# A change to a kernel

A Trainium2 kernel in raw Bass. Each change is traced through the code before it is run; then its result is given, and at the end why.

## The inputs

From the reference program:

~~~python
D_MODEL = 1024
BATCH = 1
SEQ = 1024
DEPTH = 1
GRID_W = 64
N_MIXERS = 3
HEAD_DIM = 64
D_FF = 4 * D_MODEL
D_PLE = 256
NA_HEADS = D_MODEL // HEAD_DIM
NA_KH_MAX = 8
NA_KW = 16
GQA_HEADS = D_MODEL // HEAD_DIM
GQA_KV_HEADS = GQA_HEADS // 4
GQA_GROUP = GQA_HEADS // GQA_KV_HEADS
Q_BLOCK = 128
ROPE_THETA = 10000.0
ML_HEADS = 8
ML_DV = D_MODEL // ML_HEADS
ML_DQK = ML_DV // 2
ML_CHUNK = 64
N_A = (DEPTH + N_MIXERS - 1) // N_MIXERS
N_B = (DEPTH + N_MIXERS - 2) // N_MIXERS
N_C = DEPTH // N_MIXERS
DN_ALPHA = (2 * DEPTH) ** 0.25
DN_BETA = (8 * DEPTH) ** -0.25
EPS = 1e-6
kernel_name = 'hybrid_natten_gqa_mlstm_encoder'
~~~

The reference program's inputs, by name, type and shape:

~~~text
x: float32 [1, 1024, 1024]
p: float32 [1, 1, 1024, 256]
na_w_qkv: float32 [1, 1024, 3072]
na_rpb: float32 [1, 16, 15, 31]
na_w_o: float32 [1, 1024, 1024]
gq_w_qkv: float32 [0, 1024, 1536]
gq_q_norm: float32 [0, 64]
gq_k_norm: float32 [0, 64]
gq_w_o: float32 [0, 1024, 1024]
ml_w_in: float32 [0, 1024, 3104]
ml_b_gates: float32 [0, 32]
ml_norm_g: float32 [0, 1024]
ml_w_o: float32 [0, 1024, 1024]
ln1_g: float32 [1, 1024]
ln1_b: float32 [1, 1024]
w_ff1: float32 [1, 1024, 4096]
w_ff2: float32 [1, 4096, 1024]
ln2_g: float32 [1, 1024]
ln2_b: float32 [1, 1024]
w_ple_gate: float32 [1, 1024, 1024]
w_ple_proj: float32 [1, 256, 1024]
~~~

## The kernel

This version passes the check below. Parts that the changes do not touch are left out, as marked.

~~~python
from contextlib import ExitStack
import numpy as np
import concourse.bass as bass
from concourse import mybir
P = 128
D = 1024
T = 1024
HEAD = 64
HEADS = D // HEAD
PAIRS = HEADS // 2
GRID_W = 64
ROWS = T // GRID_W
KH, KW = 8, 16
GC = 8
GROUPS = T // P
KC = D // P
HALF = 512
# ... lines 18 to 29 left out
K_, Q_ = range(2)
W_COLUMN = {K_: D, Q_: 0}
# ... lines 32 to 36 left out
GROUP_MMS = KC * len(PASSES)
PAIR_GROUPS = 4
FILL = PAIR_GROUPS * GROUP_MMS
STEP_FILL = FILL // UNITS
LAG = 2
# ... lines 42 to 47 stand in the diff
QUARTER = GROUPS // 2
AHEAD_GROUPS = ((K_, 0, 2), (K_, 1, 3), (Q_, 0, 0))
AHEAD_PRODUCTS = GROUP_MMS * len(AHEAD_GROUPS)
KC2 = KC // 2
W_HIGHS, W_LOWS = 2, 4
HIGH_STEP = {K_: (13, 16), Q_: (5 + UNITS, 8 + UNITS)}
LOW_STEP = {K_: (14, 15, 17, 18), Q_: (6 + UNITS, 7 + UNITS, 9 + UNITS, 10 + UNITS)}
# ... lines 55 to 64 left out
LN_LOAD_STEP = (11, 13)
# ... lines 66 to 99 left out
def pieces_at(steps, g):
    return [(kind, jn, i) for jn in range(1, PAIRS) for kind in steps for i, step in enumerate(steps[kind])
# ... lines 102 to 109 left out
def build_program(nc, x, p, w_qkv, rpb, w_o, ln1_g, ln1_b, w_ff1, w_ff2, ln2_g, ln2_b, w_gate, w_proj, mask, out):
    with ExitStack() as ctx:
        S = Shared()
        S.raw_at = aligned(nc.sbuf_base)
        S.raw = ctx.enter_context(nc.sbuf_tensor("weight_raw", [P, 4, D], F32))
        S.ident = ctx.enter_context(nc.sbuf_tensor("identity", [P, P], F32))
        S.act_at = aligned(nc.sbuf_base)
        S.act = [ctx.enter_context(nc.sbuf_tensor(f"act_T_{n}", [P, KC, T], F32R)) for n in ("hi", "lo")]
        S.free_at = aligned(nc.sbuf_base)
        KB = 1024
        S.x1_tile = nc.alloc_sbuf_tensor_at("x1_tile", [P, 2, D], F32, offset=S.free_at + 96 * KB)
        S.gate_w = [[nc.alloc_sbuf_tensor_at(f"gate_w_{n}{i}", [P, D], F32R, offset=S.free_at + place * KB)
                     for i, place in enumerate(places)]
                    for n, places in (("hi", (80, 88, 64, 68)), ("lo", (84, 92, 76, 72)))]
        S.ps = [ctx.enter_context(nc.psum_tensor(f"bank{i}", [P, HALF], F32)) for i in range(8)]
        S.oT = nc.dram_tensor("attention_T", [PAIRS, P, T], F32).ap()
        S.v_parts = nc.dram_tensor("v_parts", [PAIRS, P, GROUPS, 2, 2, HEAD], F32)
        S.rpb_rows = nc.dram_tensor("rpb_rows", [GC, HEADS, DR, 3 * GC], F32).ap()
        S.k_first = nc.dram_tensor("first_k", [2, P, T], F32)
        S.q_first = nc.dram_tensor("first_q", [2, P, HALF], F32)
        S.rpb_stored = ctx.enter_context(nc.semaphore("rpb_rows_stored_and_mask_in"))
        S.raw_in, S.wo_in, S.ff_in = ([ctx.enter_context(nc.semaphore(f"{n}_raw_in{i}")) for i in range(4)]
                                      for n in ("qkv", "w_o", "mlp"))
        S.x1 = nc.dram_tensor("x_after_attention", [GROUPS, P, D], F32).ap()
        S.x1T = nc.dram_tensor("x1_transposed", [2, 2, P, KC // 2, HALF], F32).ap()
        S.gated = nc.dram_tensor("gate", [GROUPS, P, D], F32).ap()
        S.embedded = nc.dram_tensor("ple_embedding", [GROUPS, P, D], F32).ap()
        S.y0 = nc.dram_tensor("residual_and_ple", [GROUPS, P, D], F32).ap()
        S.hid = nc.dram_tensor("hidden_combinations", [len(PRODUCTS), UNITS1, P, HALF], F32).ap()
        S.out_stored = ctx.enter_context(nc.semaphore("out_stored"))
        S.embed_stored = [ctx.enter_context(nc.semaphore(f"embed_stored{i}")) for i in range(3)]
        S.wo_hi, S.wo_lo = (ctx.enter_context(nc.semaphore(f"{m}_then_w_o_{n}_done"))
                            for m, n in (("v_operand_sums", "hi"), ("v_block_summed", "lo")))
        S.x1_stored = [ctx.enter_context(nc.semaphore(f"x1_stored{i}")) for i in range(2)]
        S.x11 = nc.alloc_sbuf_tensor_at("x1_T_B11", [P, KC // 2, HALF], F32, offset=S.free_at + 56 * KB)[:, :, :]
        S.whole = [nc.alloc_sbuf_tensor_at(f"x1_T_whole{q}", [P, KC // 2, P], F32, offset=at)[:, :, :]
                   for q, at in enumerate((S.free_at + 120 * KB, S.free_at + 124 * KB - 128))]
        S.x1T_stored = ctx.enter_context(nc.semaphore("x1_T_stored"))
        S.y_full, S.y_free, S.x1_ready, S.x1_turned, S.x1_copied, S.x1_lo, S.gate_hi, S.gate_lo = (
            ctx.enter_context(nc.semaphore(n)) for n in ("y_full", "y_free", "x1_ready", "x1_turned", "x1_T_copied",
                                                         "x1_T_lo_done", "gate_w_hi_done", "gate_w_lo_done"))
        S.block = ctx.enter_context(nc.Block())
# ... lines 152 to 157 left out
def qkv_chunk(w_qkv, kind, offset):
    return bass.AP(w_qkv.tensor, w_qkv.offset + W_COLUMN[kind] + offset, [[3 * D, P], [P * 3 * D, KC], [1, P]])
# ... lines 160 to 172 left out
def load_rows(sp, S, slot, a, row, rows=1, cols=D, column=0):
# ... lines 174 to 228 left out
def broadcast_row(a):
    return bass.AP(a.tensor, a.offset, [[0, P], [1, D]])
# ... lines 231 to 238 left out
def layer_norm_finish(nc, dve, row, mv, gain, shift, chain, at, deviation, count, ready):
# ... lines 240 to 242 left out
    dve.wait_ge(deviation, count)
    nc.vector.reciprocal(mv[:, 4:5], mv[:, 3:4]).then_inc(chain, 1)
    dve.wait_ge(chain, at + 6)
    for h in range(2):
        cols = slice(h * HALF, (h + 1) * HALF)
        part = row[:, cols].rearrange("p (k t) -> p k t", t=P)
        nc.vector.scalar_tensor_tensor(out=part, in0=part, scalar=mv[:, 4:5], in1=shift[:, h * KC // 2:(h + 1) * KC // 2, :],
                                       op0=ALU.mult, op1=ALU.add).then_inc(ready, 1)
def attention(nc, S, x, w_qkv, rpb, mask, w_o, p, w_proj, ln_g, ln_b, w_gate):
    with ExitStack() as ctx:
        def sb(name, shape, dt=F32):
            return ctx.enter_context(nc.sbuf_tensor(name, shape, dt))
        def sem(name):
            return ctx.enter_context(nc.semaphore(name))
        pair_places = [aligned(nc.sbuf_base)]
        q_at = pair_places[0]
        q_st = sb("q_hi_lo", [P, 2, 2, T], F32R)
        k_st = []
        for n in ("hi", "lo"):
            pair_places.append(aligned(nc.sbuf_base))
            k_st.append(sb(f"k_{n}_twice", [P, 2, 2, T], F32R))
        second_at = [place + 2 * 4 * T for place in pair_places]
        embed_at = aligned(nc.sbuf_base)
        embed_out_tile = sb("embedding_place", [P, T])
        v_at = aligned(nc.sbuf_base)
        v_cat = sb("v_hi_lo", [P, 2, GROUPS, 2, 2, HEAD], F32R)
# ... lines 269 to 280 left out
        prob_at = aligned(nc.sbuf_base)
        prob = sb("probabilities", [P, 4, NB])
        pT = [sb(f"prob_T_{n}", [P, 4, NB], F32R) for n in ("hi", "lo")]
        o_low_at = aligned(nc.sbuf_base)
        o_low = sb("out_low_part", [P, 2, HALF])
        o_st = sb("out_T", [P, T])
# ... lines 287 to 297 left out
        k_doubled = sem("k_doubled")
        v_full = sem("v_full")
        v_hi = sem("v_hi_done")
        v_lo = sem("v_lo_done")
# ... lines 302 to 308 left out
        v_stored = ple_in = [sem(f"v_stored_then_ple_raw_in{i}") for i in range(V_COUNTS)]
# ... lines 310 to 325 left out
        o_lo = sem("attention_lo_done")
        y_full, y_free = S.y_full, S.y_free
        chain = sem("ln1_chain")
        deviation = sem("ln1_deviation")
# ... lines 330 to 335 stand in the diff
        x_turned = sem("x_turned")
        x_hi = sem("x_hi_done")
        x_lo = sem("x_lo_done")
        x3_sum = w_sums = recip_done
        block = S.block
        def at(name, shape, offset, dt=F32):
            return nc.alloc_sbuf_tensor_at(name, shape, dt, offset=offset)
        BLOCK = 4 * KC2 * HALF
        def raw_and_low(name, shape, offset):
# ... lines 345 to 351 stand in the diff
        x_sum3 = raw_and_low("x_sum3", [P, KC2, HALF], pair_places[2])
        x_sum42 = raw_and_low("x_sum42", [P, KC2, T], v_at)
        x_sum_hi = [at(f"x_sum_hi{i}", [P, KC2, HALF], pair_places[1] + i * BLOCK, F32R) for i in range(2)]
        w_v_hi = [at(f"w_v_hi{i}", [P, KC2, HALF], place, F32R) for i, place in enumerate((q_at + BLOCK, S.w_at))]
        w11, w12, w_sum3, w_sum1 = (raw_and_low(f"w_v{n}", [P, KC2, HALF], place) for n, place in
                                    (("11", S.raw_at), ("12", S.raw_at + BLOCK), ("_sum3", S.w_at + BLOCK),
                                     ("_sum1", pair_places[2] + BLOCK)))
        w_sum2, w_sum4, w22 = w11, w12, w_sum1
        w11_lo = at("w_v11_low", [P, KC2, HALF], pair_places[1], F32R)
        w_kq = [raw_and_low(f"first_w_{n}", [P, KC, P], place) for n, place in (("k", S.w_at + BLOCK), ("q", prob_at))]
        w_kq_hi = [at(f"first_w_{n}_hi", [P, KC, P], place + BLOCK // 2, F32R)
                   for n, place in (("k", S.w_at + BLOCK), ("q", prob_at))]
        v_first = [at(f"v_product1_{i}", [P, HALF], place)[:, :] for i, place in
                   enumerate([inner_at + 4 * HALF * i for i in range(QUARTER - 1)] + [score_at])]
        v_five = at("v_product5", [P, QUARTER, HALF], prob_at + BLOCK)
        v_one_six = at("v_products1_6", [P, QUARTER, HALF], prob_at)
        x_part = {1: lambda part, k: S.act[part][:, k, 0:HALF], 2: lambda part, k: S.act[part][:, KC2 + k, 0:HALF],
                  3: lambda part, k: S.act[part][:, KC2 + k, HALF:T],
                  5: lambda part, k: (x_sum_hi[0], x_sum1[1])[part][:, k, :],
                  6: lambda part, k: x_sum42[1][:, k, HALF:T] if part else x_sum_hi[1][:, k, :],
                  7: lambda part, k: (x_sum_hi[0], x_sum3[1])[part][:, k, :],
                  4: lambda part, k: x_sum42[1][:, k, 0:HALF] if part else x_sum_hi[1][:, k, :]}
        x_sum_raw = {5: lambda k: x_sum1[0][:, k, :], 6: lambda k: x_sum42[0][:, k, HALF:T],
                     7: lambda k: x_sum3[0][:, k, :], 4: lambda k: x_sum42[0][:, k, 0:HALF]}
        w_raw = {1: w11[0], 2: w12[0], 5: w_sum1[0], 6: w_sum2[0], 7: w_sum3[0], 3: w_sum4[0], 4: w22[0]}
        w5_lo = at("w_v_sum1_low", [P, KC2, HALF], prob_at + BLOCK, F32R)
        w6_lo = at("w_v_sum2_low", [P, KC2, HALF], prob_at, F32R)
# ... lines 379 to 381 left out
        def v_done(p, i):
            return QUARTER * V_PRODUCTS.index(p) + i + 1
# ... lines 384 to 387 left out
        def w_parts(p, k):
            return V_PARTS.index((p, k)) + 1
        def first_w_parts(kind, i):
            return V_PARTS.index((kind - 2, i)) + 1
# ... lines 392 to 405 stand in the diff
        KB = 1024
        wo_places = [pair_places[0], pair_places[1], pair_places[2], v_at, second_at[0], second_at[1]]
        wo_late = [at(f"w_o_{n + 2}", [P, 2, D], place, F32R) for n, place in enumerate(wo_places)]
        o_raw = at("attention_tile", [P, 2, KC, P], second_at[2])
        xin = at("x_tile", [P, 2, D], S.free_at + 112 * KB)
        o_part = [at(f"attention_tile_{n}", [P, 2, KC, P], place, F32R)
                  for n, place in (("hi", S.raw_at), ("lo", S.free_at + 104 * KB))]
        x1 = S.x1_tile
        stats, mv = sb("ln1_stats", [P, 2, 2, 6]), sb("ln1_mean_var", [P, 2, 8])
        act_raw = [at(f"act_places_{i}", [P, KC, T], S.act_at + 32 * KB * i) for i in range(2)]
# ... lines 416 to 419 left out
        gain, shift = (act_raw[i][:, :, T - P:T] for i in range(2))
# ... lines 421 to 433 left out
        def chunk_there(k):
            return chunk_in[k % 4], 16 if k < 2 else 32 if k < 4 else 48 if k < 6 else 64
        W_SUM_1, W_SUM_3, W_22 = (w_added, 16), (w_added, 32), (chunk_in[1], 64)
# ... lines 437 to 441 left out
        def v_source(n):
            i = n % QUARTER
            src = (v_first_bank(i), v_five[:, i, :], v_second_bank(i), v_first_bank(i))[n // QUARTER]
            return src.rearrange("p (e d) -> p e d", d=HEAD)
        def v_there(n):
            i = n % QUARTER
            return ((v_full, v_done(2, i)), (v_sum, QUARTER + i + 1), (v_sum, 2 * QUARTER + i + 1),
                    (v_full, v_done(4, i)))[n // QUARTER]
        def x_highs(k, t):
            return 1 if k == 0 else 2 * k + t
        def x_chunk(k, t):
            first, tiles = (0, GROUPS) if t is None else (t * (GROUPS // 2), GROUPS // 2)
            src = bass.AP(x.tensor, x.offset + first * P * D + k * P, [[D, P], [P * D, tiles], [1, P]])
# ... lines 455 to 461 left out
        def x_raw_dest(k, t):
            place = x_sum42[0][:, k - KC2, :] if k >= KC2 else x_sum3[0][:, k, :]
            return place.rearrange("p (g r c) -> p r g c", r=ROWS, c=GC)[:, t * 8:t * 8 + 8, :, :]
# ... lines 465 to 468 left out
        def w_block(row, c):
            return bass.AP(w_qkv.tensor, w_qkv.offset + V_COLUMN + row * KC2 * P * 3 * D + c * HALF,
                           [[3 * D, P], [P * 3 * D, KC2], [1, HALF]])
        w, w_hi, w_lo = S.w, S.w_hi, S.w_lo
        w_q_first = at("w_q_raw", [P, KC, P], S.w_at + BLOCK + BLOCK // 2)
        def w_source(kind, jn):
            if jn == 0:
                return w_q_first[:, :, :]
            return S.raw[:, kind + 1, :].rearrange("p (k n) -> p k n", k=KC)
        proj_ps, score_ps, tile_ps, out_ps = S.ps[0:2], S.ps[2:4], S.ps[4:6], S.ps[6:8]
        Q_SCALE = HEAD ** -0.5
# ... lines 480 to 487 left out
        def p_turns_at(s):
            return [n for n, at_step in enumerate(P_TURN_STEP) if at_step == s]
        def pT_part(buf, g, first, count):
            slot = (g + first) % 4
            base = buf[:, slot, (1 - first) * P:(2 - first) * P]
            return bass.AP(base.tensor, base.offset, [list(base.ap[0]), [NB - P, count], [1, P]])
        @block.sync
        def _(sp):
            def load_w(kind, offset):
                sp.dma_start(S.raw[:, kind + 1, :].rearrange("p (k n) -> p k n", k=KC),
                             qkv_chunk(w_qkv, kind, offset)).then_inc(S.raw_in[kind], 16)
            def load_bias(h, jn):
                for qr in range(ROWS):
# ... lines 501 to 504 left out
                    src = bass.AP(S.rpb_rows.tensor, start, [[HEADS * DR * 3 * GC, GC], [1, KH * 3 * GC]])
                    sp.dma_start(bias_in[qr * GC:(qr + 1) * GC, h, r0:r0 + KH, :].rearrange("p r w -> p (r w)"), src)\
                      .then_inc(bias_loaded[h], 16)
            def k_twice(par, jn):
                for h in range(2):
                    own, other = slice(HEAD * h, HEAD * (h + 1)), slice(HEAD * (1 - h), HEAD * (2 - h))
                    for part in range(2):
                        if h == 0 and part == 0:
                            sp.wait_ge(proj_free, 2 * PAIR_GROUPS * jn + (4 + 4))
                        sp.dma_start(k_st[part][other, par, h, :].bitcast(F32),
                                     k_st[part][own, par, h, :].bitcast(F32)).then_inc(k_doubled, 16)
            def load_w_v(k):
                return sp.dma_start((w11, w12)[k // KC2][0][:, k % KC2, :],
                                    bass.AP(w_qkv.tensor, w_qkv.offset + V_COLUMN + k * P * 3 * D,
                                            [[3 * D, P], [1, HALF]]))
            def load_w_block(place, row, c):
                return sp.dma_start(place[:, :, :], w_block(row, c))
            def load_first_w(kind, k, count):
                src = bass.AP(w_qkv.tensor, w_qkv.offset + W_COLUMN[kind] + k * P * 3 * D,
                              [[3 * D, P], [P * 3 * D, count], [1, P]])
                return sp.dma_start(w_kq[kind][0][:, k:k + count, :], src)
            def store_v(n):
                c, g = v_tile_of(n)
                row = 2 * 2 * HEAD
                sp.wait_ge(v_lo, n + 1)
# ... lines 530 to 536 stand in the diff
                             bass.AP(S.v_parts, jn * P * row, [[row, P], [1, row]])).then_inc(v_in[par], 16)
            for k in range(KC):
                if k >= 4:
                    sp.wait_ge(*chunk_there(k - 4))
                    sp.wait_ge(x_turned, x_turns(k - 4, 1))
                if k == 1:
                    sp.wait_ge(chunk_in[0], 16)
                if k == 0:
                    sp.dma_start(*x_chunk(k, 0)).then_inc(chunk_in[k], 16)
                    sp.dma_start(*x_chunk(k, 1)).then_inc(x_first_in, 16)
                else:
                    sp.dma_start(*x_chunk(k, None)).then_inc(second_in if k == 1 else chunk_in[k % 4], 16)
                load_w_v(k).then_inc(chunk_in[k % 4] if k else w_first_in, 16)
                if k == 1:
                    load_first_w(K_, 0, KC2).then_inc(S.raw_in[0], 16)
                if k == KC2:
                    load_first_w(K_, KC2, KC2).then_inc(S.raw_in[1], 16)
                if k == KC2 + 1:
                    load_w_block(w_sum1[0], 0, 1).then_inc(s1_sum, 16)
            sp.wait_ge(S.raw_in[1], 16)
            sp.wait_ge(x_turned, x_turns(KC2, 1))
            load_first_w(Q_, 0, KC).then_inc(S.raw_in[1], 16)
            sp.sem_inc(out_stored, 16)
            for c in range(GC):
                src = bass.AP(rpb.tensor, rpb.offset + KW - 1 - GC - c, [[DC, HEADS * DR], [1, 3 * GC]])
                sp.dma_start(S.rpb_rows[c].rearrange("h r w -> (h r) w"), src).then_inc(S.rpb_stored, 16)
            sp.dma_start(col_mask[:, :], mask).then_inc(S.rpb_stored, 16)
            sp.wait_ge(v_full, v_done(2, QUARTER - 1))
            load_w_block(w_sum4[0], 1, 0).then_inc(w_first_in, 16)
            sp.wait_ge(proj_full, 2)
            sp.wait_ge(chunk_in[0], 48)
            load_w_block(w_sum3[0], 0, 0).then_inc(chunk_in[0], 16)
            def store_first(e):
                kind, t, _ = AHEAD_GROUPS[e]
                sp.wait_ge(proj_free, 4 + 2 * (e + 1))
# ... lines 572 to 594 stand in the diff
                store_v(n)
            sp.wait_ge(first_lo, w_parts(5, KC2 - 1))
# ... lines 597 to 619 stand in the diff
                store_v(n)
            for h in range(2):
                load_bias(h, 1)
            def next_w(kind, jn):
                sp.wait_ge(w_hi, high_count(kind, jn - 1))
# ... lines 625 to 629 left out
            def store_out(j):
                sp.wait_ge(out_done, 4 * j + (4 + 2))
                sp.dma_start(bass.AP(S.oT.tensor, j * P * T, [[T, P], [1, T]]), o_st[:, :]).then_inc(out_stored, 16)
            for j in range(LAST):
# ... lines 634 to 640 left out
                        load_rows(sp, S, k, w_proj, k * P).then_inc(ple_in[k], 16)
                if j:
                    load_bias(1, j + 1)
                    store_out(j - 1)
                sp.wait_ge(pv_done, UNITS * j + 3)
# ... lines 646 to 651 stand in the diff
                if j == LAST - 1:
                    sp.wait_ge(w_lo, low_count(Q_, LAST))
                    load_p(0)
                k_twice(1 - j % 2, j + 1)
# ... lines 656 to 664 left out
            for u in range(2 * GROUPS):
                t, half = divmod(u, 2)
                if u in LN_LOAD_STEP:
                    place, a = ((gain, ln_g), (shift, ln_b))[LN_LOAD_STEP.index(u)]
                    sp.wait_ge(proj_full, PAIR_GROUPS * PAIRS)
                    src = bass.AP(a.tensor, a.offset, [[0, P], [P, KC], [1, P]])
                    sp.dma_start(place, src).then_inc(ln_in, 16)
                if u in EARLY_LOAD_STEP:
                    i = EARLY_LOAD_STEP.index(u)
                    sp.wait_ge(out_stored, 16 * PAIRS)
                    sp.dma_start(early_raw(i)[:, 0:LAST, :], bass.AP(S.oT.tensor, i * P, [[T, P], [P * T, LAST], [1, P]]))\
# ... lines 676 to 688 left out
            for i in range(2):
                sp.dma_start(o_raw[:, i, 0:LAST, :],
                             bass.AP(S.oT.tensor, (2 + i) * P, [[T, P], [P * T, LAST], [1, P]])).then_inc(o_in[i], 16)
# ... lines 692 to 695 left out
            def load_attention(t, par):
                sp.wait_ge(o_lo, t + 1)
                sp.dma_start(o_raw[:, par, :, :], bass.AP(S.oT.tensor, t * P, [[T, P], [P * T, KC], [1, P]]))\
# ... lines 699 to 738 left out
        def _(pool):
# ... lines 740 to 744 left out
            def split(kind, jn, i):
                part = slice(i * KC // W_LOWS, (i + 1) * KC // W_LOWS)
# ... lines 747 to 765 left out
            def difference(out, a, b, count):
                nc.gpsimd.tensor_tensor(out, a, b, ALU.subtract).then_inc(count, 1)
            def add_w_block(place, row, c, nth):
                if nth:
                    pool.wait_ge(w_added, 16 * nth)
                nc.gpsimd.dma_start(place[:, :, :], w_block(row, c), accum_op=ALU.add).then_inc(w_added, 16)
# ... lines 772 to 782 left out
            pool.wait_ge(chunk_in[0], 64)
# ... lines 784 to 794 left out
            def wo_high(n, half):
                cols = slice(half * HALF, (half + 1) * HALF)
# ... lines 797 to 838 left out
        def _(act):
            def split(kind, jn, i):
                part = slice(i * KC // W_HIGHS, (i + 1) * KC // W_HIGHS)
                act.wait_ge(S.raw_in[kind], 16 * jn + 16 + (32 if kind == Q_ else 0))
                if jn:
                    act.wait_ge(proj_full, PAIR_GROUPS * (jn - 1) + 2 * (kind + 1))
                else:
                    act.wait_ge(v_full, v_done(3, QUARTER - 1))
                nc.scalar.activation(w[0][:, kind, part, :], w_source(kind, jn)[:, part, :], ACT.Copy).then_inc(w_hi, 1)
            def evac(jn, gi, h):
                par, kind, t = jn % 2, gi // 2, gi % 2
                dst, rows = (q_st if kind == Q_ else k_st[0]), slice(HEAD * h, HEAD * (h + 1))
                act.wait_ge(proj_full, PAIR_GROUPS * jn + (gi + 1))
                nc.scalar.activation(dst[rows, par, h, t * HALF:(t + 1) * HALF], proj_ps[gi % 2][rows, :],
                                     ACT.Copy, scale=Q_SCALE if kind == Q_ else 1.0).then_inc(proj_hi, 1)
            def w_v_high(p, k):
                if p in (1, 2):
                    chunk = k + KC2 * (p == 2)
                    act.wait_ge(*(chunk_there(chunk) if chunk else (w_first_in, 16)))
                else:
                    act.wait_ge(*{5: W_SUM_1, 6: (w_sum, w_summed(2, k)), 7: W_SUM_3,
                                  3: (w_sum, w_summed(4, k)), 4: W_22}[p])
                if V_PRODUCTS.index(p) >= 2:
                    act.wait_ge(v_full, v_done(V_PRODUCTS[V_PRODUCTS.index(p) - 2], QUARTER - 1))
                nc.scalar.activation(w_high(p)[:, k, :], w_raw[p][:, k, :], ACT.Copy, scale=-1.0 if p == 3 else 1.0)\
                    .then_inc(first_hi, 1)
            def x_sum_high(p, k):
                if p == 5:
                    act.wait_ge(t1_sum, x_turns(k, 1))
                    act.wait_ge(v_full, v_done(1, QUARTER - 1))
                elif p == 6:
                    act.wait_ge(v_operand_sum, operand(6, k))
                elif p == 7:
                    act.wait_ge(x3_sum, 2 * k + 2)
                    act.wait_ge(v_full, v_done(5, QUARTER - 1))
                else:
                    act.wait_ge(v_operand_sum, operand(4, k))
                    act.wait_ge(v_full, v_done(6, QUARTER - 1))
# ... lines 877 to 884 left out
            def first_w_high(kind, i):
                part = slice(i * KC2, (i + 1) * KC2)
                act.wait_ge(*(S.raw_in[1], 32) if kind == Q_ else (S.raw_in[i], 16))
                nc.scalar.activation(w_kq_hi[kind][:, part, :], w_kq[kind][0][:, part, :], ACT.Copy).then_inc(first_hi, 1)
            def first_evac(e):
                kind, _, bank = AHEAD_GROUPS[e]
                act.wait_ge(proj_full, e + 1)
                nc.scalar.activation(kq_place[e][:, 0, :], S.ps[bank][:, :], ACT.Copy,
                                     scale=Q_SCALE if kind == Q_ else 1.0).then_inc(proj_hi, 2)
            def v_copy(p, i):
                if p == 6:
                    act.wait_ge(v_sum, i + 1)
                else:
                    act.wait_ge(v_full, v_done(p, i))
                if p in (5, 6) and i == 2:
                    act.wait_ge(v_full, v_done(p, QUARTER - 1))
                out, bank = {1: (v_first[i], v_first_bank), 5: (v_five[:, i, :], v_second_bank),
                             6: (v_one_six[:, i, :], v_first_bank)}[p]
# ... lines 903 to 909 stand in the diff
                act.wait_ge(x_turned, 2 * k + t + 1)
                nc.scalar.activation(x_dest(0, k, t), x_chunk_T(k, t), ACT.Copy).then_inc(x_hi, 1)
            def turned_tile(j, u):
                g = u % GROUPS
                act.wait_ge(turned, UNITS * j + (u + 1))
                act.wait_ge(pv_done, UNITS * j + (u + 1))
                for first, count in runs_of(g):
                    at = first - blocks_of(g)[0]
                    last = nc.scalar.activation(pT_part(pT[0], g, first, count),
                                                tile_ps[u % 2][:, at * P:(at + count) * P].rearrange(
                                                    "p (b q) -> p b q", b=count), ACT.Copy)
# ... lines 921 to 928 left out
            def out_low(j, h, b):
                act.wait_ge(pv_done, UNITS * j + (GROUPS * h + (5 if b == 0 else 8) + 3))
                act.wait_ge(out_done, 4 * j + (2 * h + b + 1))
                nc.scalar.activation(o_low[0:HEAD, b, :], out_ps[b][HEAD:P, :], ACT.Copy).then_inc(low_done, 1)
            def proj_work(s):
                if s in PROJ_STEP:
                    k = PROJ_STEP.index(s)
                    act.wait_ge(proj_full, PAIR_GROUPS * PAIRS - 1)
                    act.wait_ge(ple_in[k], v_stores(k) + 16)
# ... lines 938 to 963 left out
            w_v_high(1, 0)
            x_raw_copy(0, 1)
            for k in range(1, KC):
                if k == 1:
                    w_v_high(1, 1)
# ... lines 969 to 979 left out
                if k < KC - 1:
                    w_v_high(1 + (k + 1) // KC2, (k + 1) % KC2)
# ... lines 982 to 986 left out
            for i in range(W_HIGHS):
                first_w_high(Q_, i)
            x_sum_high(5, KC2 - 1)
            for k in range(KC2):
                w_v_high(5, k)
# ... lines 992 to 994 left out
            for k in range(KC2):
                w_v_high(6, k)
                x_sum_high(6, k)
                v_high(k)
            for i in range(QUARTER):
                v_copy(5, i)
            for k in range(2):
                w_v_high(7, k)
                x_sum_high(7, k)
            for i in range(2):
                v_copy(6, i)
                w_v_high(7, KC2 // 2 + i)
                x_sum_high(7, KC2 // 2 + i)
            for i in range(2, QUARTER):
                v_copy(6, i)
            for k in range(KC2):
# ... lines 1011 to 1019 stand in the diff
            for n in range(2 * QUARTER + 2, 3 * QUARTER):
                v_high(n)
            for g in range(-UNITS, 0):
                for piece in pieces_at(HIGH_STEP, g):
                    split(*piece)
            for n in range(3 * QUARTER, V_TILES - 1):
# ... lines 1026 to 1031 stand in the diff
                if g == 2 * WEIGH:
                    for i in range(V_COUNTS):
                        act.wait_ge(v_stored[i], v_stores(i))
                for u in embeds_at(last - 1):
                    embedded(u)
# ... lines 1037 to 1073 left out
        def _(dve):
            def evac(jn, gi, h):
                par, kind, cols = jn % 2, gi // 2, slice(gi % 2 * HALF, (gi % 2 + 1) * HALF)
                own, other = slice(HEAD * h, HEAD * (h + 1)), slice(HEAD * (1 - h), HEAD * (2 - h))
                src = proj_ps[gi % 2][own, :]
                dve.wait_ge(proj_hi, 2 * PAIR_GROUPS * jn + (2 * gi + h + 1))
                if kind == Q_:
# ... lines 1081 to 1083 left out
                else:
                    low = nc.vector.tensor_tensor(k_st[1][own, par, h, cols], src, k_st[0][own, par, h, cols].bitcast(F32),
# ... lines 1086 to 1116 left out
            def first_w_low(kind, i):
                part = slice(i * KC2, (i + 1) * KC2)
# ... lines 1119 to 1121 left out
            def first_evac(e):
                kind, _, bank = AHEAD_GROUPS[e]
                hi, low = (kq_place[e][:, part, :] for part in range(2))
                dve.wait_ge(proj_hi, 2 * (e + 1))
                if kind == Q_:
# ... lines 1127 to 1131 left out
            def v_total(p, i):
                dve.wait_ge(v_full, v_done(p, i))
# ... lines 1134 to 1142 left out
            def v_low(n):
                dve.wait_ge(v_hi, n + 1)
                parts = v_place_of(n)
                nc.vector.tensor_tensor(parts[:, :, 1, :], v_source(n), parts[:, :, 0, :].bitcast(F32),
                                        ALU.subtract).then_inc(v_lo, 1)
# ... lines 1148 to 1158 left out
            def turned_tile(j, u):
                dve.wait_ge(turned_hi, UNITS * j + (u + 1))
                g = u % GROUPS
                for first, count in runs_of(g):
                    at = first - blocks_of(g)[0]
                    last = nc.vector.tensor_tensor(
                        pT_part(pT[1], g, first, count),
                        tile_ps[u % 2][:, at * P:(at + count) * P].rearrange("p (b q) -> p b q", b=count),
                        pT_part(pT[0], g, first, count).bitcast(F32), ALU.subtract)
# ... lines 1168 to 1186 left out
            def out_sum(j, h, b):
# ... lines 1188 to 1190 left out
                nc.vector.tensor_tensor(o_st[HEAD * h:HEAD * (h + 1), b * HALF:(b + 1) * HALF],
                                        out_ps[b][0:HEAD, :], o_low[0:HEAD, b, :], ALU.add).then_inc(out_done, 1)
# ... lines 1193 to 1214 left out
            for i in range(W_HIGHS):
                first_w_low(Q_, i)
# ... lines 1217 to 1230 left out
            for k in range(KC2):
                w_v_low(6, k)
                x_sum_low(6, k)
                v_low(k)
# ... lines 1235 to 1241 left out
                w_sum_fourth(k)
            for k in range(KC2):
                w_v_low(3, k)
            for k in range(KC2):
# ... lines 1246 to 1255 stand in the diff
                if n == V_TILES - 2:
                    add_bias(0, 0)
                v_low(n)
                if n == V_TILES - 2:
# ... lines 1260 to 1306 left out
            def tile(t, par, nth):
# ... lines 1308 to 1310 left out
                for h in range(2):
                    cols = slice(h * HALF, (h + 1) * HALF)
# ... lines 1313 to 1326 left out
        def _(pe):
            def project(first, last):
                for m in range(first, last):
# ... lines 1330 to 1334 left out
                    if jn == 0 and i == 0:
                        pe.wait_ge(w_lo, low_count(Q_, 0))
# ... lines 1337 to 1343 left out
            def turn_x(k, t):
                if k == 0 and t:
                    pe.wait_ge(x_first_in, 16)
# ... lines 1347 to 1360 left out
            def idle_products(count):
                for _ in range(count):
                    nc.tensor.matmul(S.ps[7][:, 0:P], score[:, 0, 0:P], score[:, 0, 0:P], start=True, stop=True)
            def v_products(p, i, k, passes=(0, 1, 2)):
# ... lines 1365 to 1370 left out
                if k == KC2 - 1 and (1 in passes if p in (1, 2) else True):
                    mm.then_inc(v_full, 1)
# ... lines 1373 to 1387 left out
            def first_project(e, k):
                kind, t, bank = AHEAD_GROUPS[e]
# ... lines 1390 to 1392 left out
                for n, (wp, ap) in enumerate(PASSES):
# ... lines 1394 to 1398 left out
            def v_product(p):
                for k, i in [(2 * n + m, i) for n in range(KC2 // 2) for i in range(QUARTER) for m in range(2)]:
                    if p == 4 and (k, i) == (KC2 // 2, QUARTER - 1):
                        pe.wait_ge(v_lo, 3 * QUARTER)
# ... lines 1403 to 1407 left out
                    if k == 0:
# ... lines 1409 to 1413 left out
                        elif p == 6:
                            pe.wait_ge(v_lo, i + 1)
# ... lines 1416 to 1420 left out
            def turn_p(j, u):
                pe.wait_ge(prob_ready, UNITS * j + (u + 1))
                pe.wait_ge(turned_lo, UNITS * j + (u + 1))
                if j == 0 and u < 2:
                    pe.wait_ge(v_lo, 3 * QUARTER + u + 1)
                for i in range(len(blocks_of(u % GROUPS))):
                    mm = nc.tensor.transpose(tile_ps[u % 2][:, i * P:(i + 1) * P],
                                             prob[:, u % 4, i * P:(i + 1) * P], S.ident[:, :])
                mm.then_inc(turned, 1)
            def scores(par, j, u):
                h, g = u // GROUPS, u % GROUPS
                keys = blocks_of(g)
# ... lines 1433 to 1438 stand in the diff
                for part in range(2):
                    mm = nc.tensor.matmul(score_ps[u % 2][:, 0:P * len(keys)], q_st[:, par, h, g * P:(g + 1) * P],
                                          k_st[part][:, par, h, cols], start=(part == 0), stop=(part == 1))
                mm.then_inc(score_full, 1)
            def weigh_v(par, j, nth, h, k):
                u = GROUPS * h + min(k + 1, GROUPS - 1)
                pe.wait_ge(turned_lo, UNITS * j + (u + 1 + 2))
                if k == 0:
                    if h == 0 and j == 0:
                        pe.wait_ge(v_lo, V_TILES)
# ... lines 1449 to 1467 left out
            def turn_p_rows(n):
                c, th = n % 2, n // 2
                pe.wait_ge(ple_in[2 + th], v_stores(2 + th) + 64)
# ... lines 1471 to 1480 left out
            def embed(u):
# ... lines 1482 to 1491 left out
                for k in range(PC):
                    for n, (wp, ap) in enumerate(PASSES):
# ... lines 1494 to 1497 left out
            def out_products(t, par, k, h, tile):
                for n, (wp, ap) in enumerate(PASSES):
# ... lines 1500 to 1541 left out
            pe.wait_ge(v_lo, 2 * QUARTER + 1)
            project(AHEAD_PRODUCTS, AHEAD)
            pe.wait_ge(v_lo, 3 * QUARTER)
# ... lines 1545 to 1592 left out
PREP = (1, 5, 6, 2, 7, 4, 3)
# ... lines 1594 to 1609 left out
def mlp(nc, S, w_ff1, w_ff2, ln_g, ln_b, w_gate, out):
    with ExitStack() as ctx:
        def at(name, shape, offset, dt=F32):
            return nc.alloc_sbuf_tensor_at(name, shape, dt, offset=offset)
        def sem(name):
            return ctx.enter_context(nc.semaphore(name))
# ... lines 1616 to 1672 left out
        raw_in = [sem(f"w_ff1_in{i}") for i in range(2)]
# ... lines 1674 to 1725 left out
        def w1_part(part, u, p):
            place = (7 * u + PREP.index(p)) % W1_PLACES
# ... lines 1728 to 1802 left out
        def _(sp):
            def load_w1(u):
# ... lines 1805 to 1809 left out
                sp.dma_start(half, bass.AP(w_ff1.tensor, w_ff1.offset + UNIT * u, [[FF, P], [P * FF, KC], [1, UNIT]]))\
                  .then_inc(raw_in[u % 2], 16)
            def load_block(place, half, cols, count):
                src = bass.AP(w_gate.tensor, w_gate.offset + half * KH4 * P * D + cols * HALF, [[D, P], [P * D, KH4], [1, HALF]])
                sp.dma_start(place, src).then_inc(count, 16)
# ... lines 1815 to 1956 left out
        def _(act):
# ... lines 1958 to 1979 left out
            def w1_high(u, i):
                p = PREP[i]
                at = 7 * u + i
                if at >= W1_PLACES:
                    unit, before = divmod(at - W1_PLACES, 7)
                    act.wait_ge(full[PREP[before]], unit + 1)
# ... lines 1986 to 1991 left out
                if p in (1, 2, 4):
                    act.wait_ge(raw_in[u % 2], 16 * (u // 2 + 1))
# ... lines 1994 to 2188 left out
        def _(dve):
# ... lines 2190 to 2216 left out
            def sub(dst, a, b, count):
                nc.vector.tensor_tensor(dst, a, b, ALU.subtract).then_inc(count, 1)
            def sums_1_3(u):
                dve.wait_ge(raw_in[u % 2], 16 * (u // 2 + 1))
# ... lines 2221 to 2376 left out
            def plus(dst, bank, other, count):
                nc.vector.tensor_tensor(dst, bank, other, ALU.add).then_inc(count, 1)
# ... lines 2379 to 2384 left out
            for u in range(UNITS1 + 1):
                mine, before = u < UNITS1, u - 1
                if u:
                    dve.wait_ge(full[3], before + 1)
                    dve.wait_ge(evacuated, evacuations(before + 1, 6))
# ... lines 2390 to 2395 left out
                if u:
                    dve.wait_ge(full[4], before + 1)
                    dve.wait_ge(p1_copied, before + 1)
                    if before:
                        dve.wait_ge(hid_stored[A12], 16 * before)
                        dve.wait_ge(hs_done, in_units(before, HS4))
                    plus(stage[:, A12, :], bank_b(before), first_product[:, before % 2, :], evacuated)
                    dve.wait_ge(square_done, in_units(before + 1, A21))
                    dve.wait_ge(square_done, in_units(before + 1, A22))
                    hidden_sum(before, HS1, A21, A22, ALU.add)
                    dve.wait_ge(square_done, in_units(before + 1, A11))
# ... lines 2407 to 2420 left out
                if u:
                    dve.wait_ge(hs_done, in_units(before + 1, HS1))
                    hidden_sum(before, HS2, HS1, A11, ALU.subtract)
                    dve.wait_ge(square_done, in_units(before + 1, A12))
                    dve.wait_ge(hs_done, in_units(before + 1, HS2))
# ... lines 2426 to 2732 left out
~~~

## The check

Each version is built for the chip and then run in the instruction-level simulator with its race detector on. The run must end, and the outputs must be finite and agree with the reference within bounds. A version can fail by a data race, a semaphore race, a deadlock, NaN or inf, wrong values, a read of memory that it has not written, or a refusal by the build. The simulator fills memory that was never written with NaN and refuses most reads of bytes that still belong to an earlier tile.

## Change 1, to the kernel above

~~~diff
--- before.py
+++ after.py
@@ -42,6 +42,8 @@
 AHEAD = FILL - LAG * STEP_FILL
 V_TILES = 2 * GROUPS
 V_COUNTS = 4
+V_PLACES = (0, 1, 2, 0, 3, 1, 2, 0, 4, 5, 3, 1, 2, 0, 6, 3)
+V_KEPT = {4: 2, 5: 3, 6: 2}
 V_PRODUCTS = (1, 2, 5, 6, 7, 3, 4)
 V_SUMS = (5, 6, 7, 4)
 V_BLOCKS = ((0, 0), (1, 1), (0, 1), (1, 0))
@@ -330,6 +332,7 @@
         x1_ready, x1_stored = S.x1_ready, S.x1_stored
         chunk_in = [sem(f"chunk_in{k}") for k in range(4)]
         x_first_in, w_first_in = S.raw_in[3], S.raw_in[2]
+        k_second_in = x_first_in
         first_hi, first_lo = sem("first_w_v_hi_done"), sem("first_w_v_lo_done")
         first_step = sem("zeros_and_first_copy_done")
         ident_step = sem("identity_and_bias_place_step")
@@ -345,7 +348,8 @@
             return at(name, shape, offset), at(f"{name}_lo", shape, offset, F32R)
         x_places = [at(f"x_chunk{k}", [P, D], prob_at + 4 * D * k)[:, :] for k in range(4)]
         v_place = [at(f"v_tile_parts{i}", [P, HALF // HEAD, 2, HEAD], place, F32R)
-                   for i, place in enumerate((o_low_at, o_low_at + 4 * D, embed_at, S.raw_at))]
+                   for i, place in enumerate((o_low_at, o_low_at + 4 * D, embed_at, S.raw_at, prob_at + BLOCK, prob_at + BLOCK + 4 * D,
+                               S.raw_at + 3 * 4 * D))]
         kq_place = [at(f"first_k_q_parts{e}", [P, 2, HALF], place, F32R)
                     for e, place in enumerate((o_low_at, o_low_at + 4 * D, embed_at))]
         x_sum1 = raw_and_low("x_sum1", [P, KC2, HALF], q_at)
@@ -392,14 +396,21 @@
         def x_sum_parts(p, k):
             return KC2 * V_SUMS.index(p) + k + 1
         def v_place_of(n):
-            return v_place[n if n < 3 else (0, 3, 1, 2)[(n - 3) % 4]]
+            return v_place[V_PLACES[n]]
+        def v_store_count(n):
+            place = V_PLACES[n]
+            if place in V_KEPT:
+                before = [q for q in V_KEPT if q < place and V_KEPT[q] == V_KEPT[place]]
+                return chunk_in[V_KEPT[place]], 64 + 16 * (len(before) + 1)
+            return v_stored[place], 16 * (V_PLACES[:n + 1].count(place) + (place < len(AHEAD_GROUPS)))
         def v_place_free(n):
-            if n < 3:
-                return v_stored[n], 16
-            before = n - 3 if n == 3 else n - 4
-            return v_stored[before % V_COUNTS], v_stores(before % V_COUNTS, before // V_COUNTS + 1)
-        def v_stores(i, count=V_TILES // V_COUNTS):
-            return 16 * (count + (i < len(AHEAD_GROUPS)))
+            place = V_PLACES[n]
+            before = [m for m in range(n) if V_PLACES[m] == place]
+            if before:
+                return v_store_count(before[-1])
+            return (v_stored[place], 16) if place < len(AHEAD_GROUPS) else (v_lo, QUARTER + 2 * (place - 3))
+        def v_stores(i):
+            return v_store_count(max(n for n in range(V_TILES) if V_PLACES[n] == i))[1]
         def v_tile_of(n):
             c, th = V_BLOCKS[n // QUARTER]
             return c, QUARTER * th + n % QUARTER
@@ -530,7 +541,7 @@
                 dst = bass.AP(S.v_parts, (c * (PAIRS // 2) * P * GROUPS + g) * row,
                               [[GROUPS * row, P], [P * GROUPS * row, PAIRS // 2], [1, row]])
                 sp.dma_start(dst, v_place_of(n)[:, :, :, :].bitcast(F32)
-                             .rearrange("p (j h) a d -> p j (h a d)", h=2)).then_inc(v_stored[n % V_COUNTS], 16)
+                             .rearrange("p (j h) a d -> p j (h a d)", h=2)).then_inc(v_store_count(n)[0], 16)
             def load_v(par, jn):
                 row = GROUPS * 2 * 2 * HEAD
                 sp.dma_start(v_cat[:, par, :, :, :, :].bitcast(F32).rearrange("p g h a d -> p (g h a d)"),
@@ -572,23 +583,21 @@
                 place, width = (S.q_first, HALF) if kind == Q_ else (S.k_first, T)
                 sp.dma_start(bass.AP(place, t * HALF, [[width, P], [P * width, 2], [1, HALF]]),
                              kq_place[e][:, :, :].bitcast(F32)).then_inc(v_stored[e], 16)
-            def load_first():
-                sp.wait_ge(v_full, v_done(7, QUARTER - 1))
-                sp.wait_ge(S.raw_in[Q_], 32)
-                sp.dma_start(w_q_first[:, :, :], qkv_chunk(w_qkv, Q_, 0)).then_inc(S.raw_in[Q_], 16)
-                for e in range(len(AHEAD_GROUPS)):
-                    sp.wait_ge(v_stored[e], 16)
-                for part in range(2):
-                    for rows in (slice(0, HEAD), slice(HEAD, P)):
-                        sp.dma_start(k_st[part][rows, 0, :, :].bitcast(F32),
-                                     bass.AP(S.k_first, part * P * T, [[T, HEAD], [HEAD * T, 2], [1, T]]))\
-                          .then_inc(k_doubled, 16)
+            def load_first_q():
+                sp.wait_ge(v_full, v_done(5, QUARTER - 1))
+                sp.wait_ge(v_stored[2], 16)
                 for h in range(2):
                     for part in range(2):
                         rows = slice(HEAD * ((h + part) % 2), HEAD * ((h + part) % 2 + 1))
                         sp.dma_start(q_st[rows, 0, h, 0:HALF].bitcast(F32),
                                      bass.AP(S.q_first, (part * P + h * HEAD) * HALF, [[HALF, HEAD], [1, HALF]]))\
                           .then_inc(k_doubled, 16)
+            def load_first_k(t):
+                for part in range(2):
+                    for rows in (slice(0, HEAD), slice(HEAD, P)):
+                        sp.dma_start(k_st[part][rows, 0, :, t * HALF:(t + 1) * HALF].bitcast(F32),
+                                     bass.AP(S.k_first, part * P * T + t * HALF, [[T, HEAD], [HEAD * T, 2], [1, HALF]]))\
+                          .then_inc(k_second_in if t else k_doubled, 16)
             for e in range(len(AHEAD_GROUPS)):
                 store_first(e)
             for n in range(QUARTER):
@@ -597,23 +606,31 @@
             sp.wait_ge(w_sum, w_summed(2, KC2 - 1))
             sp.wait_ge(chunk_in[1], 48)
             load_w_block(w22[0], 1, 1).then_inc(chunk_in[1], 16)
+            load_first_q()
             sp.wait_ge(ident_step, 3)
             sp.wait_ge(S.rpb_stored, 16 * (GC + 1))
             sp.sem_inc(bias_ready, 2)
             for h in range(2):
                 load_bias(h, 0)
-            load_first()
             sp.wait_ge(w_sum, w_summed(4, KC2 - 1))
             sp.wait_ge(S.raw_in[K_], 16)
             load_w(K_, P)
+            sp.wait_ge(v_full, v_done(7, QUARTER - 1))
+            sp.wait_ge(S.raw_in[Q_], 32)
+            sp.dma_start(w_q_first[:, :, :], qkv_chunk(w_qkv, Q_, 0)).then_inc(S.raw_in[Q_], 16)
+            for i in range(2):
+                sp.wait_ge(v_stored[i], 16)
+            load_first_k(0)
             for n in range(QUARTER, 2 * QUARTER):
                 store_v(n)
+            load_first_k(1)
             sp.wait_ge(v_full, v_done(3, QUARTER - 1))
+            sp.wait_ge(S.raw_in[Q_], 48)
             load_w(Q_, P)
             for n in range(2 * QUARTER, 3 * QUARTER):
                 store_v(n)
-            for i in range(V_COUNTS):
-                sp.wait_ge(v_stored[i], v_stores(i, 3))
+            for n in list(range(QUARTER)) + list(range(2 * QUARTER, 3 * QUARTER)):
+                sp.wait_ge(*v_store_count(n))
             sp.wait_ge(v_full, v_done(4, QUARTER - 1))
             load_v(0, 0)
             for n in range(3 * QUARTER, V_TILES):
@@ -646,6 +663,8 @@
                 if j + 1 == PAIRS // 2:
                     for i in range(V_COUNTS):
                         sp.wait_ge(v_stored[i], v_stores(i))
+                    for n in (2 * QUARTER + 1, V_TILES - 2):
+                        sp.wait_ge(*v_store_count(n))
                 load_v(1 - j % 2, j + 1)
                 if j + 2 < PAIRS:
                     next_w(Q_, j + 2)
@@ -903,7 +922,7 @@
                 nc.scalar.activation(out, bank(i), ACT.Copy).then_inc(v_copied, 1)
             def v_high(n):
                 act.wait_ge(*v_there(n))
-                if n != QUARTER:
+                if n not in (QUARTER, V_TILES - 2):
                     act.wait_ge(*v_place_free(n))
                 nc.scalar.activation(v_place_of(n)[:, :, 0, :], v_source(n), ACT.Copy).then_inc(v_hi, 1)
             def x_high(k, t):
@@ -1011,9 +1030,13 @@
                 w_v_high(3, k)
             for k in range(KC2):
                 x_sum_high(4, k)
-            for k in range(KC2):
+            for k in range(2):
                 w_v_high(4, k)
-            for n in range(QUARTER, 2 * QUARTER + 2):
+            for n in range(QUARTER, 2 * QUARTER):
+                v_high(n)
+            for k in range(2, KC2):
+                w_v_high(4, k)
+            for n in range(2 * QUARTER, 2 * QUARTER + 2):
                 v_high(n)
             for i in range(W_HIGHS):
                 split(Q_, 0, i)
@@ -1026,6 +1049,8 @@
                 v_high(n)
             softmax_exp(0, 0)
             v_high(V_TILES - 1)
+            for n in (2 * QUARTER, 2 * QUARTER + 1):
+                act.wait_ge(*v_store_count(n))
             for g in range(STEPS):
                 j, s = divmod(g, UNITS)
                 last = g - UNITS * LAST
@@ -1246,10 +1271,10 @@
                 x_sum_low(4, k)
             for i in range(QUARTER):
                 v_total(7, i)
+            for n in range(QUARTER, 2 * QUARTER):
+                v_low(n)
             for k in range(KC2):
                 w_v_low(4, k)
-            for n in range(QUARTER, 2 * QUARTER):
-                v_low(n)
             for i in range(QUARTER):
                 v_total(3, i)
             for n in range(2 * QUARTER, V_TILES):
@@ -1433,6 +1458,8 @@
                 cols = slice((g + keys[0]) * P, (g + keys[-1] + 1) * P)
                 if u == 0:
                     pe.wait_ge(k_doubled, 64 * j + 128)
+                if j == 0 and u == GROUPS // 2 - 1:
+                    pe.wait_ge(k_second_in, 16 + 64)
                 if g % (GROUPS // 2) == 0:
                     pe.wait_ge(proj_free, 2 * PAIR_GROUPS * j + (2 * (2 + g // 4) + h + 1 + 4))
                 pe.wait_ge(score_done, UNITS * j + (u + 1))
~~~

### Trace

1. The hunks in order.
 - Constants: `V_PLACES`, `V_KEPT`.
 - `k_second_in = x_first_in`, which is `S.raw_in[3]`.
 - `v_place` gains places 4 and 5 at `prob_at + BLOCK` and 4 KiB later, and place 6 at `S.raw_at + 3*4*D`.
 - New `v_store_count`, `v_place_free` and `v_stores`.
 - `store_v` increments the semaphore that `v_store_count` names.
 - `load_first` is split into `load_first_q` and `load_first_k(t)`.
 - The SP queue is reordered, and the waits before `load_v(0, 0)` are changed.
 - Waits are added at `j + 1 == PAIRS // 2`.
 - `v_high` skips the place wait for 14 too; Act interleaves `v_high(4..7)` with `w_v_high(4, k)`; Act waits for stores 8 and 9.
 - DVE moves `v_low(4..7)` ahead of `w_v_low(4, k)`.
 - PE gains a `k_second_in` wait.

2. Places and counts by hand. Place 0 holds n = 0, 3, 7, 13; place 1 holds 1, 5, 11; place 2 holds 2, 6, 12; place 3 holds 4, 10, 15; places 4, 5, 6 hold 8, 9, 14. `v_stored[0]` gets 16 from `store_first`, then 32, 48, 64, 80. Places 1 and 2 end at 64, place 3 at 48. Tiles 8 and 9 go to `chunk_in[2]` and `chunk_in[3]` at 80, tile 14 to `chunk_in[2]` at 96. The base of 64 agrees with the loads: k = 2 adds x and w, 32, and k = 6 adds 32.

3. Can two stores on one semaphore fill each other's count? The Trainium skill's DMA page warns that two DMAs in flight on one semaphore let a wait pass early. For place 0, store 3 follows `v_lo` 4, which follows `v_high(3)`, which waits `v_stored[0]` at 32, so store 0 has landed. The same holds for 7 and 13, and for the other places. For `chunk_in[2]`, SP waits on `v_store_count(8)`, 80, before it issues any store from 12 on. The increments are therefore in single file.

4. Place 4 and place 5 lie over `v_five`, 8192 bytes at `prob_at + BLOCK`. Each place is 8*2*64*4 = 4096 bytes: place 4 covers rows 0 and 1 of `v_five`, place 5 rows 2 and 3. `v_place_free(8)` gives `v_lo` at 4 + 2 = 6, so `v_low(4)` and `v_low(5)` have read their rows; tile 9 waits for 8. Act itself read those rows in `v_high(4..7)`, earlier on its strict FIFO queue and ahead of those lows. `w5_lo` served product 5 and is past.

5. Does `v_total(3, i)` still read `v_five`? Its body is left out. Act's `v_high(8)` waits only `v_sum` 9, so a read of row 1 by `v_total(3, 1)` would conflict. The printed scaling `-1.0 if p == 3` and `v_one_six` fit a sum that does not read `v_five`. `v_one_six` lies at `prob_at`, below place 4. Nothing printed shows a read of `v_five` there; some doubt stays.

6. Places 4 and 5 later become `prob`/`pT`. `pT_part` indexes three blocks, so an NB of 384 is likely: `prob` ends at 6144 and `pT` runs over both places. `softmax_exp(0, 0)` then writes below 8192. Act's new waits for stores 8 and 9 stand before the step loop and hence before `turned_tile` writes `pT[0]`; DVE writes `pT[1]` only after `turned_hi`. Those waits close it.

7. Place 6 is `S.raw[:, 3, :]`, bytes 12288 to 16384, the second half of `w12`/`w_sum4`. `v_high(14)` has no place wait, yet `v_there(14)` is `v_done(4, 2)`. Product 4 comes after product 3 on PE, and matmuls complete in program order, so the last reader of that operand has finished. `load_w` uses slots 1 and 2 only. Slot 3 is next used by a late load, after SP's wait for 96 at j = 3 as far as the printed order shows.

8. Tile 4 at place 3, `S.raw_at`, also skips the wait and now goes earlier on Act. It needs `v_sum` 5, from `v_total(7, 0)`, which DVE issues after `w_sum_fourth` and `w_v_low(6, k)`; the `w11` readers are behind it.

9. `load_w(K_, P)` lost the product 7 wait that `load_first()` held ahead of it. It writes bytes 4096 to 8192 of raw, half of `w11`. The remaining wait is `w_summed(4, KC2 - 1)`. `w_v_low(6)` is earlier on DVE and needs the high part, so Act's read is done; product 6 uses `w6_lo` at `prob_at`. The product 7 operand is `w_sum3` at `S.w_at + BLOCK`, elsewhere. No reader is exposed.

10. `load_first_q` moves up to product 5. It writes par 0 of `q_st`, the 8192 bytes from `q_at`, where `x_sum1` lies. Its raw and low forms share the bytes, and the low form's reader is product 5, awaited in full with `v_done(5, 3)`. `w_v_hi[0]` begins at `q_at + BLOCK`, outside. The DRAM source is covered by `v_stored[2]` at 16.

11. `load_first_k(0)` writes par 0 of both `k_st` tiles, over `x_sum_hi[0]` and `x_sum3`, both last read by product 7, awaited just above. `v_stored[0]` and `[1]` at 16 cover both halves of the DRAM source. `x_sum_hi[1]` is at par 1. `k_doubled`: four loads for q and four for half 0 make 128, matching `64 * j + 128`. Half 1 adds 64 to the earlier 16 of `x_first_in`, matching `16 + 64`.

12. Is u = 3 early enough for the second half of K? With eight-column groups and a window of sixteen, group 2 reads keys 1 to 3, up to column 512; group 3 reads key 4. The wait at `u == GROUPS // 2 - 1` is u = 3, which fits. Next-pair `k_twice` first waits `proj_free` at 16, which needs pair 1's K projections, hence after the 128 wait.

13. Deadlock? `w_v_high(4, 0)` waits product 7, then `v_high(4..7)` need `v_total(7)` and stores 0 to 3, issued long before on SP. DVE's `v_low(4..7)` need only those highs, then `w_v_low(4)` follows Act's remaining highs. Product 3 needs `w_v_low(3)`, placed earlier. SP's stores 4 to 7 wait `v_lo` 5 to 8, and `load_first_k(1)` follows. No cycle appears.

14. Consumers of V. `load_v(0, 0)` reads c = 0: tiles 0 to 3 and 8 to 11, exactly those awaited. At j = 3 the final counts 80, 64, 64, 48 and 96 cover c = 1. The `w_q_first` load takes `raw_in[Q_]` from 32 to 48, and the new 48 wait keeps `load_w(Q_, P)` apart. `out_low` over place 0 follows Act's `v_stored` waits at `2 * WEIGH`.

15. No fault follows from the printed lines. The riskiest new access is `v_high(8)` over `v_five`, closed by `v_lo` 6, with the unseen `v_total` body as the residue. The forecast is a pass.

Verdict before the run: it passes the check (chance of passing: 80 in 100).

### Result

The version passed the check.

## Why change 1 passed

A near version failed with a semaphore race:

~~~text
SemaphoreRace: SP (I-257) increments semaphore 102:qkv_raw_in1 from 48 to 64 and is not ordered after Activation (I-1561)'s wait for it >= 48, which can be met by SP (I-237) (incremented it to 48) and also by this update: on hardware the wait may pass after either.
~~~

From that version to this one:

~~~diff
--- before.py
+++ after.py
@@ -333,4 +333,5 @@
         chunk_in = [sem(f"chunk_in{k}") for k in range(4)]
         x_first_in, w_first_in = S.raw_in[3], S.raw_in[2]
+        k_second_in = x_first_in
         first_hi, first_lo = sem("first_w_v_hi_done"), sem("first_w_v_lo_done")
         first_step = sem("zeros_and_first_copy_done")
@@ -597,5 +598,5 @@
                         sp.dma_start(k_st[part][rows, 0, :, t * HALF:(t + 1) * HALF].bitcast(F32),
                                      bass.AP(S.k_first, part * P * T + t * HALF, [[T, HEAD], [HEAD * T, 2], [1, HALF]]))\
-                          .then_inc(k_doubled, 16)
+                          .then_inc(k_second_in if t else k_doubled, 16)
             for e in range(len(AHEAD_GROUPS)):
                 store_first(e)
@@ -625,4 +626,5 @@
             load_first_k(1)
             sp.wait_ge(v_full, v_done(3, QUARTER - 1))
+            sp.wait_ge(S.raw_in[Q_], 48)
             load_w(Q_, P)
             for n in range(2 * QUARTER, 3 * QUARTER):
@@ -1456,7 +1458,7 @@
                 cols = slice((g + keys[0]) * P, (g + keys[-1] + 1) * P)
                 if u == 0:
-                    pe.wait_ge(k_doubled, 64 * j + (192 if j else 128))
+                    pe.wait_ge(k_doubled, 64 * j + 128)
                 if j == 0 and u == GROUPS // 2 - 1:
-                    pe.wait_ge(k_doubled, 192)
+                    pe.wait_ge(k_second_in, 16 + 64)
                 if g % (GROUPS // 2) == 0:
                     pe.wait_ge(proj_free, 2 * PAIR_GROUPS * j + (2 * (2 + g // 4) + h + 1 + 4))
~~~

The weak place is `S.raw_in[Q_]`, which the near version's message calls `qkv_raw_in1`. The load into `w_q_first` takes it from 32 to 48, and `load_w(Q_, P)` takes it to 64. Act's `split(Q_, 0, i)` waits for `16 * jn + 16 + 32`, so 48.

The near version had nothing on SP between the two loads that waits for 48. `v_done(3, QUARTER - 1)` tracks matmuls, not that load. The message says the wait for 48 can be met by I-237 and also by I-257. These are likely the `w_q_first` load and `load_w(Q_, P)`.

This version adds `sp.wait_ge(S.raw_in[Q_], 48)`. The second load is issued only once the first has counted in full, so its increments cannot serve the wait for 48. The rule comes from the message. The Trainium skill's DMA page agrees: with two DMAs in flight on one semaphore, early completions of the second can fill the count. The harm on a chip, Act reading an unfinished `w_q_first`, is not run.

The kernel before the change also lacked this wait in its printed lines. What ordered the pair there is likely Act's wait for store 4 in `v_high(8)`, ahead of `split(Q_, 0, i)`: SP issued that store after the `w_q_first` load.

The trace in hindsight. The forecast was right. Step 14 decided it, with "the new 48 wait keeps `load_w(Q_, P)` apart", though in half a sentence. Step 5 says "Act's `v_high(8)` waits only `v_sum` 9", but `n not in (QUARTER, V_TILES - 2)` lets 8 through, so it also waits `v_lo` at 4 + 2 = 6, as step 4 counts. Step 5's open doubt about `v_total(3, i)` rested on left-out lines. The pass settles it for the simulator's run. Step 6 guessed NB, and step 12 guessed the block windows.

To carry over. When a reorder leaves two DMA loads on one semaphore and a third engine waits for the first load's count, check that the second load is ordered after that engine's wait, or that the issuing queue waits for that count before it starts the second load, or that the waiting engine already knows the first load complete, as Act likely did before the change by its wait for store 4.
